# Layer-1 q/k staging through one shared buffer with a copied transposed q, and the weight matmuls reordered so the low-part products come last

A Trainium2 kernel in raw Bass, reviewed for correctness before it was run.

## The reference

~~~python
import jax, jax.numpy as jnp
from jax import lax
import numpy as np
D_MODEL = 2048
BATCH = 1
SEQ = 256
DEPTH = 2
CHUNK = 64
RMS_EPS = 1e-6
A_HEAD_DIM = 64
A_HEADS = (D_MODEL // 2) // A_HEAD_DIM
A_KV_HEADS = A_HEADS // 4
A_Q_PER_KV = A_HEADS // A_KV_HEADS
A_WIDTH = A_HEADS * A_HEAD_DIM
A_KV_WIDTH = A_KV_HEADS * A_HEAD_DIM
WINDOW = 128
WIN_CHUNKS = WINDOW // CHUNK
BAND = WIN_CHUNKS * CHUNK
GMLP_BLOCK = 128
B_GROUP_DIM = 128
B_GROUPS = (D_MODEL // 2) // B_GROUP_DIM
B_WIDTH = B_GROUPS * B_GROUP_DIM
HYB_IN_WIDTH = A_WIDTH + 2 * A_KV_WIDTH + 2 * B_WIDTH
HYB_MIX_WIDTH = A_WIDTH + B_WIDTH
C_HEAD_DIM = 128
C_HEADS = D_MODEL // C_HEAD_DIM
C_WIDTH = C_HEADS * C_HEAD_DIM
SB_QBLOCK = 128
FFN_HIDDEN = ((8 * D_MODEL // 3 + 255) // 256) * 256
N_EVEN = (DEPTH + 1) // 2
N_ODD = DEPTH // 2
kernel_name = "hybrid_swa_gmlp_stickbreaking_encoder"
def rms_norm(x, w):
    xf = x.astype(jnp.float32)
    y = xf * lax.rsqrt(jnp.mean(xf * xf, axis=-1, keepdims=True) + RMS_EPS)
    return (y * w.astype(jnp.float32)).astype(x.dtype)
def alibi_slopes(n_heads):
    return jnp.asarray(2.0 ** (-8.0 * np.arange(1, n_heads + 1) / n_heads), dtype=jnp.float32)
def sliding_window_sink_attention(q, k, v, q_norm_w, k_norm_w, sinks):
    b, s = q.shape[0], q.shape[1]
    nc = s // CHUNK
    qf = rms_norm(q, q_norm_w).astype(jnp.float32) * (A_HEAD_DIM ** -0.5)
    kf = rms_norm(k, k_norm_w).astype(jnp.float32)
    vf = v.astype(jnp.float32)
    qc = qf.reshape(b, nc, CHUNK, A_KV_HEADS, A_Q_PER_KV, A_HEAD_DIM)
    def band(t):
        tc = t.reshape(b, nc, CHUNK, A_KV_HEADS, A_HEAD_DIM)
        tp = jnp.pad(tc, ((0, 0), (WIN_CHUNKS - 1, 0), (0, 0), (0, 0), (0, 0)))
        return jnp.concatenate([tp[:, o:o + nc] for o in range(WIN_CHUNKS)], axis=2)
    kb, vb = band(kf), band(vf)
    logits = jnp.einsum('bnqhgd,bnkhd->bnhgqk', qc, kb)
    qi = jnp.arange(CHUNK)
    ki = jnp.arange(BAND)
    dist = jnp.abs(qi[:, None] - ki[None, :] + (WIN_CHUNKS - 1) * CHUNK).astype(jnp.float32)
    slopes = alibi_slopes(A_HEADS).reshape(A_KV_HEADS, A_Q_PER_KV, 1, 1)
    key_pos = (jnp.arange(nc)[:, None] - (WIN_CHUNKS - 1)) * CHUNK + ki[None, :]
    valid = (key_pos >= 0)[:, None, None, None, :]
    logits = jnp.where(valid, logits - slopes * dist, -jnp.inf)
    sink = sinks.astype(jnp.float32).reshape(A_KV_HEADS, A_Q_PER_KV, 1, 1)
    m = jnp.maximum(jnp.max(logits, axis=-1, keepdims=True), sink)
    p = jnp.exp(logits - m)
    probs = p / (jnp.sum(p, axis=-1, keepdims=True) + jnp.exp(sink - m))
    o = jnp.einsum('bnhgqk,bnkhd->bnqhgd', probs, vb)
    return o.reshape(b, s, A_WIDTH)
def spatial_gating(u, g, gate_norm_w, w_spatial, b_spatial):
    b, s = u.shape[0], u.shape[1]
    nb = s // GMLP_BLOCK
    u = jax.nn.gelu(u).reshape(b, nb, GMLP_BLOCK, B_GROUPS, B_GROUP_DIM)
    g = rms_norm(jax.nn.gelu(g).reshape(b, s, B_GROUPS, B_GROUP_DIM), gate_norm_w)
    g = g.reshape(b, nb, GMLP_BLOCK, B_GROUPS, B_GROUP_DIM)
    idx = jnp.arange(GMLP_BLOCK) // CHUNK
    chunk_causal = idx[None, :] <= idx[:, None]
    ws = jnp.where(chunk_causal[None], w_spatial, 0.0).astype(g.dtype)
    gate = jnp.einsum('gij,bnjgc->bnigc', ws, g) + b_spatial.T.astype(g.dtype)[:, :, None]
    return (u * gate).reshape(b, s, B_WIDTH)
def stick_breaking_attention(q, k, v):
    b, s = q.shape[0], q.shape[1]
    qf = q.astype(jnp.float32) * (C_HEAD_DIM ** -0.5)
    kf = k.astype(jnp.float32)
    vf = v.astype(jnp.float32)
    outs = []
    for i in range(s // SB_QBLOCK):
        q0, q1 = i * SB_QBLOCK, (i + 1) * SB_QBLOCK
        z = jnp.einsum('bqhd,bkhd->bhqk', qf[:, q0:q1], kf[:, :q1])
        mask = (q0 + jnp.arange(SB_QBLOCK))[:, None] > jnp.arange(q1)[None, :]
        log_beta = jax.nn.log_sigmoid(z)
        log_keep = jnp.where(mask, jax.nn.log_sigmoid(-z), 0.0)
        later = lax.cumsum(log_keep, axis=3, reverse=True) - log_keep
        w = jnp.where(mask, jnp.exp(log_beta + later), 0.0)
        outs.append(jnp.einsum('bhqk,bkhd->bqhd', w, vf[:, :q1]))
    return jnp.concatenate(outs, axis=1).reshape(b, s, C_WIDTH)
def swiglu(h, w_gate, w_up, w_down):
    return (jax.nn.silu(h @ w_gate) * (h @ w_up)) @ w_down
def setup_inputs(seed: int = 0) -> dict:
    key = jax.random.key(seed)
    ks = jax.random.split(key, 20)
    nrm = lambda k, shape, scale: jax.random.normal(k, shape, jnp.float32) * scale
    return {
        "x": nrm(ks[0], (BATCH, SEQ, D_MODEL), 1.0),
        "mixer_norm_w": 1.0 + nrm(ks[1], (DEPTH, D_MODEL), 0.02),
        "ffn_norm_w": 1.0 + nrm(ks[2], (DEPTH, D_MODEL), 0.02),
        "w_ffn_gate": nrm(ks[3], (DEPTH, D_MODEL, FFN_HIDDEN), D_MODEL ** -0.5),
        "w_ffn_up": nrm(ks[4], (DEPTH, D_MODEL, FFN_HIDDEN), D_MODEL ** -0.5),
        "w_ffn_down": nrm(ks[5], (DEPTH, FFN_HIDDEN, D_MODEL), FFN_HIDDEN ** -0.5),
        "hyb_w_in": nrm(ks[6], (N_EVEN, D_MODEL, HYB_IN_WIDTH), D_MODEL ** -0.5),
        "hyb_q_norm_w": 1.0 + nrm(ks[7], (N_EVEN, A_HEAD_DIM), 0.02),
        "hyb_k_norm_w": 1.0 + nrm(ks[8], (N_EVEN, A_HEAD_DIM), 0.02),
        "hyb_sinks": nrm(ks[9], (N_EVEN, A_HEADS), 0.5),
        "hyb_gate_norm_w": 1.0 + nrm(ks[10], (N_EVEN, B_GROUPS, B_GROUP_DIM), 0.02),
        "hyb_w_spatial": nrm(ks[11], (N_EVEN, B_GROUPS, GMLP_BLOCK, GMLP_BLOCK), GMLP_BLOCK ** -0.5),
        "hyb_b_spatial": 1.0 + nrm(ks[12], (N_EVEN, B_GROUPS, GMLP_BLOCK), 0.02),
        "hyb_w_out": nrm(ks[13], (N_EVEN, HYB_MIX_WIDTH, D_MODEL), HYB_MIX_WIDTH ** -0.5),
        "sb_w_qkv": nrm(ks[14], (N_ODD, D_MODEL, 3 * C_WIDTH), D_MODEL ** -0.5),
        "sb_w_out": nrm(ks[15], (N_ODD, C_WIDTH, D_MODEL), C_WIDTH ** -0.5),
    }
def reference(x, mixer_norm_w, ffn_norm_w, w_ffn_gate, w_ffn_up, w_ffn_down,
              hyb_w_in, hyb_q_norm_w, hyb_k_norm_w, hyb_sinks, hyb_gate_norm_w,
              hyb_w_spatial, hyb_b_spatial, hyb_w_out, sb_w_qkv, sb_w_out):
    b, s, _ = x.shape
    a_split = [A_WIDTH, A_WIDTH + A_KV_WIDTH, A_WIDTH + 2 * A_KV_WIDTH,
               A_WIDTH + 2 * A_KV_WIDTH + B_WIDTH]
    for layer in range(DEPTH):
        j = layer // 2
        h = rms_norm(x, mixer_norm_w[layer])
        if layer % 2 == 0:
            proj = h @ hyb_w_in[j]
            q, k, v, u, g = jnp.split(proj, a_split, axis=-1)
            q = q.reshape(b, s, A_HEADS, A_HEAD_DIM)
            k = k.reshape(b, s, A_KV_HEADS, A_HEAD_DIM)
            v = v.reshape(b, s, A_KV_HEADS, A_HEAD_DIM)
            attn = sliding_window_sink_attention(q, k, v, hyb_q_norm_w[j], hyb_k_norm_w[j], hyb_sinks[j])
            sgu = spatial_gating(u, g, hyb_gate_norm_w[j], hyb_w_spatial[j], hyb_b_spatial[j])
            mixed = jnp.concatenate([attn.astype(x.dtype), sgu.astype(x.dtype)], axis=-1) @ hyb_w_out[j]
        else:
            qkv = (h @ sb_w_qkv[j]).reshape(b, s, 3, C_HEADS, C_HEAD_DIM)
            o = stick_breaking_attention(qkv[:, :, 0], qkv[:, :, 1], qkv[:, :, 2])
            mixed = o.astype(x.dtype) @ sb_w_out[j]
        x = x + mixed
        h = rms_norm(x, ffn_norm_w[layer])
        x = x + swiglu(h, w_ffn_gate[layer], w_ffn_up[layer], w_ffn_down[layer])
    return x
_drawn_inputs = setup_inputs
def setup_inputs(seed=0):
    import zlib
    import numpy as np
    out = dict(_drawn_inputs(seed))
    spreads = {}
    factors = {'mixer_norm_w': 2.754,
     'ffn_norm_w': 3.141,
     'hyb_q_norm_w': 8.0,
     'hyb_k_norm_w': 8.0,
     'hyb_sinks': 7.168,
     'hyb_gate_norm_w': 7.041,
     'hyb_b_spatial': 6.128}
    for name, (base, spread) in spreads.items():
        noise = np.random.default_rng([zlib.crc32(name.encode()), seed]).standard_normal(out[name].shape)
        drawn = base * np.exp(spread * noise) if base else spread * noise
        out[name] = __import__('jax').numpy.asarray(drawn.astype(out[name].dtype))
    for name, factor in factors.items():
        out[name] = (out[name] * factor).astype(out[name].dtype)
    return out
~~~

## The kernel before

This version passed the check below.

Parts that the change does not touch are left out, as marked.

~~~python
from contextlib import ExitStack
import numpy as np
import concourse.bass as bass
import concourse.mybir as mybir
from concourse.alu_op_type import AluOpType as ALU
F32 = mybir.dt.float32
F32R = mybir.dt.float32r
ACTF = mybir.ActivationFunctionType
AX = mybir.AxisListType
P = 128
SEQ = 256
D = 2048
TT = SEQ // P
KT = D // P
CH = 512
FFN = 5632
FK = FFN // P
EPS = 1e-6
A_DIM, A_HEADS, A_KV = 64, 16, 4
A_PER = A_HEADS // A_KV
A_W, A_KVW = A_HEADS * A_DIM, A_KV * A_DIM
CHUNK = 64
B_GROUPS, B_DIM = 8, 128
B_W = B_GROUPS * B_DIM
C_DIM, C_HEADS = 128, 16
GRP = CH // P
BLK = 32
QUARTERS = P // BLK
PARTS = [4, 4, 3]
FEED_FORWARD = [ph for n, part in enumerate(PARTS) for ph in (("up", part, 2, KT, n), ("down", 1, D // CH, 4 * part, n))]
PHASES = [
    ("in", 1, 7, KT, 0), ("out", 1, D // CH, KT, 0), *FEED_FORWARD,
    ("qkv", 4, 3, KT, 0), ("out", 1, D // CH, KT, 0), *FEED_FORWARD,
]
LAYER1 = len(PHASES) // 2
RING = 4
UNIT = 4
XT_PIECES = [0, 2, 4, 6, 8, 12, KT]
PIECE_AT = {0: 0, 1: 1, 2: 2, 3: 3, 4: 4, 6: 5}
WARM_UP = 14
AHEAD = 2
FOLD_LAG = 6
Z_LAG = 6
class Half:
    def __init__(self, index, s, c, k0, last_k):
        self.index, self.s, self.c, self.k0 = index, s, c, k0
        self.unit, self.part = index // 2, index % 2
        self.slot, self.raw_slot = index % RING, index // 2 % RING
        self.opens, self.closes = k0 == 0, k0 + 2 == last_k
class Iteration:
    def __init__(self, ph, i, base, chunk0):
        self.ph, self.i, self.base = ph, i, base
        units = [(c, k) for c in range(ph.chunks) for k in range(0, ph.tiles, UNIT)]
        self.paired = ph.name in ("out", "down") or ph.name in ("up", "qkv") and i == 0 and ph.part == 0
        if self.paired:
            late = ph.tiles - UNIT
# ... lines 57 to 61 left out
    def last_half(self, c):
        return self.base + self.ends[c] - 1
    def pair(self, c):
        return (self.chunk0 + c) % 2
    def fold_at(self, c):
        return self.ends[c] + (2 if self.paired and c == 1 and self.ph.name != "up" else 0)
    def z_at(self):
        return self.fold_at(1) + Z_LAG
class Phase:
# ... lines 71 to 87 left out
    def turn(self, i, k=0):
        return self.turn0 + i * self.turns + k
    def fold(self, i):
        return self.fold0 + i
def make_phases():
    out, sums, taken = [], [0] * 6, [0, 0]
    for n in range(len(PHASES)):
        ph = Phase(n, tuple(sums), taken)
        out.append(ph)
        for k, more in enumerate((ph.adds, ph.renews, ph.count if ph.name == "up" else 0, 0 if ph.adds else ph.count * ph.chunks,
                                  ph.count * ph.turns, ph.folds)):
            sums[k] += int(more)
    return out
PH = make_phases()
ITERATIONS = [it for ph in PH for it in ph.iterations]
HALVES = [(it, h) for it in ITERATIONS for h in it.halves]
CHUNKS = [(it, c) for it in ITERATIONS for c in range(it.ph.chunks)]
FOLDS = [(it.ph.name != "qkv", it.i) for it in ITERATIONS if it.ph.folds
         for c in ([1] if it.ph.name == "up" else range(2) if it.ph.name == "qkv" else range(it.ph.chunks))]
def splits(F):
    return sum(split for split, _ in FOLDS[:F])
def running(g):
    return [(it, g - it.base) for it in ITERATIONS if 0 <= g - it.base < it.slots + 16]
BLOCKS = 2 * A_KV
BLOCK0 = 22
IN_END = PH[0].iterations[0].slots
def block_start(n):
    return BLOCK0 + 4 * n
IN_TURNS = sorted(
    [(15, "k"), (21, "q0"), (29, "q1"), (45, "gate0"), (50, "mix0"), (IN_END + 1, "gate1"), (IN_END + 4, "mix1")]
# ... lines 118 to 120 left out
IN_TURN = {name: k for k, (_, name) in enumerate(IN_TURNS)}
ROOT = {name: n for n, name in enumerate(["x", "k", "q0", "q1", "g0", "g1", "ffn0", "mix1", "ffn1"])}
SLOPES = [float(np.float32(2.0 ** (-8.0 * (h + 1) / A_HEADS))) for h in range(A_HEADS)]
def roots_per(name):
    return {"x": TT, "k": TT * A_KV, "q0": TT * 8, "q1": TT * 8, "g0": TT * GRP, "g1": TT * GRP}.get(name, TT)
LOG_EXP_SET = 6
RENEWALS = [(1, "ffn0"), (2, "mix1"), (3, "ffn1")]
RESIDUALS = sum(ph.name in ("out", "down") for ph in PH)
# ... lines 129 to 132 left out
def build(nc, x, xT, normw, w_gate, w_up, w_down, w_in, qkw, sinks, gnw, ws, bs, w_out0, w_qkv, w_out1,
          ident, dist, tri, strict, out):
    es = ExitStack()
    with es:
        def sem(name):
            return es.enter_context(nc.semaphore(name))
        def sb(name, shape, dt=F32, ctx=None):
            return (ctx or es).enter_context(nc.sbuf_tensor(name, shape, dt))
# ... lines 141 to 174 left out
        with ExitStack() as c0:
# ... lines 176 to 180 left out
            wsT = sb("wsT", [P, B_GROUPS, P], F32, c0)
            gnw_sb = sb("gnw_sb", [P, B_W], F32, c0)
            dist_sb = sb("dist_sb", [P, 3 * P], F32, c0)
            with ExitStack() as c1:
                xT_raw = sb("xT_raw", [P, KT, SEQ], F32, c1)
            att = sb("att", [P, 2, A_PER * SEQ], F32, c0)
            gs = sb("gs", [P, TT, CH], F32, c0)
            us = sb("us", [P, TT, CH], F32, c0)
            pT = sb("pT", [P, 2, CH], F32, c0)
        with ExitStack() as c2:
            hid = sb("hid", [P, TT, CH], F32, c2)
        with ExitStack() as c3:
            qk1 = sb("qk1", [P, 2, TT, CH], F32, c3)
            v1 = sb("v1", [P, TT, CH], F32, c3)
            kT1 = sb("kT1", [P, GRP, SEQ], F32, c3)
            zs = sb("zs", [P, 2, 2, 3 * P], F32, c3)
            soft = sb("soft", [P, 2, 2, 3 * P], F32, c3)
            soft_hi = sb("soft_hi", [P, 2, 2, 3 * P], F32R, c3)
            soft_lo = sb("soft_lo", [P, 2, 2, 3 * P], F32R, c3)
            work = sb("work", [P, 2, 2, 3 * P], F32, c3)
        acc = es.enter_context(nc.psum_tensor("acc", [P, 2, TT, CH], F32))
        turn = es.enter_context(nc.psum_tensor("turn", [P, 2 * CH], F32))
        zb = es.enter_context(nc.psum_tensor("zb", [P, 2 * CH], F32))
        xt_squares = [kv[:, :, :].rearrange("p a b -> p (a b)"), k2[:, :, :, :, :].rearrange("p a b c d -> p (a b c d)"),
                      v2[:, :, :, :, :].rearrange("p a b c d -> p (a b c d)"), kT[:, :, :].rearrange("p a b -> p (a b)")]
        xt_landed = [sem(f"xt_landed{q}") for q in range(len(XT_PIECES) - 1)]
        first_landed = [sem(f"first_landed{u}") for u in range(2)]
# ... lines 208 to 222 left out
        x_added = sem("x_added")
        fold_done, fold_out, fold_landed, fold_hi, fold_lo = (sem(n) for n in ("fold_done", "fold_out", "fold_landed", "fold_hi", "fold_lo"))
        squared = sem("squared")
        root_var, root_log, root_y = sem("root_var"), sem("root_log"), sem("root_y")
        dve_chain = sem("dve_chain")
        scale_ready = sem("scale_ready")
        a_squared = sem("a_squared")
        k_ready, v_ready, q_ready = sem("k_ready"), sem("v_ready"), sem("q_ready")
        logits_done, logits_read = sem("logits_done"), sem("logits_read")
        top_ready, exp_done, p_ready = sem("top_ready"), sem("exp_done"), sem("p_ready")
        g_gelu, g_ready = sem("g_gelu"), sem("g_ready")
        u_gelu, mix_ready = sem("u_gelu"), sem("mix_ready")
        silu_done = sem("silu_done")
        z_done, z_copied, z_abs, z_exp, z_log = (sem(n) for n in ("z_done", "z_copied", "z_abs", "z_exp", "z_log"))
        soft_made, soft_ready, soft_rounded, soft_split = (sem(n) for n in ("soft_made", "soft_ready", "soft_rounded", "soft_split"))
        sum_done, diff_ready = sem("sum_done"), sem("diff_ready")
        masks_rounded = sem("masks_rounded")
        k1_copied = sem("k1_copied")
        w_exp, w_ready = sem("w_exp"), sem("w_ready")
        stored, last_stored = sem("stored"), sem("last_stored")
        SMALL = [(ident_sb[:], ident), (tri_sb[:], tri), (strict_sb[:], strict), (dist_sb[:], dist),
                 (sinks_sb[:], sinks), (bs_sb[:], bs), (qkw_sb[:, 0:2], qkw), (gnw_sb[:], gnw),
                 (wsT[0:CHUNK], ws[0:CHUNK]), (wsT[CHUNK:P, :, CHUNK:P], ws[CHUNK:P, :, CHUNK:P])]
        def f32(ap):
            return ap.bitcast(F32)
        def lhs(ph):
            return (m_hi, m_lo) if ph.name in ("out", "down") else (xT_hi, xT_lo)
        u_col, g_col = A_W + 2 * A_KVW, A_W + 2 * A_KVW + B_W
        IN_COLS = [A_W, 0, CH, g_col, u_col, g_col + CH, u_col + CH]
        def weights(ph, i, c):
# ... lines 253 to 266 left out
        blocks = nc.dram_tensor("blocks", (TT, P, CH), F32, kind="Internal").ap()
        def by_tile(ap):
            return ap.rearrange("p k (a t) -> p k a t", t=BLK)
        def spread_tiles(F):
            return spread[:, F % 2, :, :, :].rearrange("p t q (k b) -> p k (t q) b", k=GRP)
        block = es.enter_context(nc.Block())
        @block.sync
        def _(sp):
            def load_x(piece):
                k0, k1 = XT_PIECES[piece:piece + 2]
                sp.dma_start(xT_raw[:, k0:k1, :], xT[:, k0:k1, :]).then_inc(xt_landed[piece], 16)
            def unit(it, h):
                ph, u = it.ph, h.unit
# ... lines 280 to 289 left out
                if u >= RING:
                    sp.wait_ge(lo_ready, 2 * (u - RING) + 2)
                sp.dma_start(raw[:, h.raw_slot, :, :], src).then_inc(raw_landed[h.raw_slot], 16)
            for it, h in HALVES:
# ... lines 294 to 300 left out
        def _(pool):
            nc.gpsimd.memset(ones_sb[:], 1.0).then_inc(cleared, 1)
            pool.wait_ge(cleared, 1)
            nc.gpsimd.memset(wsT[CHUNK:P, :, 0:CHUNK], 0.0).then_inc(cleared, 1)
            pool.wait_ge(hi_ready, 9)
            for dst, src in SMALL:
                pool.dma_start(dst, src).then_inc(small_landed, 16)
            def bounce(F):
                pool.wait_ge(fold_done, F + 1)
                pool.dma_start(blocks.rearrange("t p n -> p t n"), folded[:, :, :]).then_inc(fold_out, 16)
                pool.wait_ge(fold_out, 16 * F + 16)
                if F >= 2:
                    split, g = FOLDS[F - 2]
                    if split:
                        pool.wait_ge(fold_lo, splits(F - 2) + 1)
                    else:
                        pool.wait_ge(z_done, 2 * g + 2)
                for b in range(QUARTERS):
                    pool.dma_start(spread[b * BLK:(b + 1) * BLK, F % 2, :, :, :].rearrange("j t a r -> j (t a) r"),
                                   blocks[:, :, b * P:(b + 1) * P].rearrange("t (a j) r -> j (t a) r", a=QUARTERS)).then_inc(fold_landed, 16)
                pool.wait_ge(fold_landed, 16 * QUARTERS * (F + 1))
            for F in range(len(FOLDS)):
                bounce(F)
            base = 2 * (D // CH) * (RESIDUALS - 1)
            for c in range(D // CH - 1):
                pool.wait_ge(x_added, base + 2 * c + 2)
                pool.dma_start(out.rearrange("(t p) d -> p t d", p=P)[:, :, c * CH:(c + 1) * CH],
                               x_sb[:, :, c * CH:(c + 1) * CH]).then_inc(stored, 16)
            pool.wait_ge(stored, 16 * (D // CH - 1))
        @block.scalar
        def _(act):
# ... lines 332 to 337 left out
            def other_table():
                loaded[0] = None
            act.dma_start(normw_sb[:], normw).then_inc(nw_landed, 16)
            log_and_exp()
            def half(it, h):
                if h.index in PIECE_AT:
                    piece = PIECE_AT[h.index]
                    act.wait_ge(xt_landed[piece], 16)
                    if piece == 0:
                        act.wait_ge(nw_landed, 16)
                    for k in range(*XT_PIECES[piece:piece + 2]):
                        ins = nc.scalar.activation(xT_hi[:, k, :], xT_raw[:, k, :], ACTF.Copy, scale=normw_sb[:, 0, k:k + 1])
                    ins.then_inc(xt_hi, 1)
                if h.index in (0, 2):
                    act.wait_ge(first_landed[h.unit], 16)
                elif h.part == 0 or h.index in (1, 3):
                    act.wait_ge(raw_landed[h.raw_slot], 16 * (h.unit // RING + 1))
                if h.index >= RING:
                    act.wait_ge(products_done, 2 * (h.index - RING) + 2)
                nc.scalar.activation(w_hi[:, h.slot, :, :], raw[:, h.raw_slot, 2 * h.part:2 * h.part + 2, :], ACTF.Copy).then_inc(hi_ready, 1)
            def take_hi(K, dst, src, scale=None):
                act.wait_ge(turned, K + 1)
                for n, (d, s) in enumerate(zip(dst, src)):
                    if scale is None:
# ... lines 362 to 364 left out
                ins.then_inc(act_took, 1)
            def fold_take_hi(F, dst, src, scale=None):
                act.wait_ge(fold_landed, 16 * QUARTERS * (F + 1))
                for n, (d, s) in enumerate(zip(dst, src)):
                    if scale is None:
# ... lines 370 to 373 left out
            def take_root(name):
                r, n = ROOT[name], roots_per(name)
                log_and_exp()
                act.wait_ge(root_var, r + 1)
                nc.scalar.activation(log[:, 0:n], var[:, 0:n], ACTF.Ln).then_inc(root_log, 1)
                act.wait_ge(root_log, r + 1)
                nc.scalar.activation(root[:, 0:n], log[:, 0:n], ACTF.Exp, scale=-0.5).then_inc(root_y, 1)
            def residual(it, t):
                before, row, name = residual_of(it.ph)
                if row is None:
                    return
                for c in range(it.ph.chunks):
                    if t == it.ends[c]:
                        for tt in range(TT):
                            act.wait_ge(x_added, 2 * (before * (D // CH) + c) + tt + 1)
                            nc.scalar.activation(zb[:, tt * CH:(tt + 1) * CH], x_sb[:, tt, c * CH:(c + 1) * CH], ACTF.Square,
                                                 accum_out=squares[:, tt, c:c + 1]).then_inc(squared, 1)
                    if t == it.fold_at(c) + FOLD_LAG:
                        F = it.ph.fold(c)
# ... lines 393 to 397 left out
            def in_work(t):
                ph = PH[0]
                if 3 <= t <= 6:
                    nc.scalar.activation(xt_squares[t - 3], xT_raw[:, 4 * t - 12:4 * t - 8, :].rearrange("p k t -> p (k t)"),
                                         ACTF.Square).then_inc(xt_squared, 1)
                if t == 9:
                    take_root("x")
                if t == 12:
                    act.wait_ge(acc_read, 2)
                    nc.scalar.activation(sq[:, :, 0:A_KVW], kv[:, :, 0:A_KVW], ACTF.Square).then_inc(a_squared, 1)
                    take_root("k")
                if t == 16:
                    nc.scalar.activation(tri_r[:, :], tri_sb[:, :], ACTF.Copy)
                    nc.scalar.activation(ones_r[:, :], ones_sb[:, :], ACTF.Copy).then_inc(masks_rounded, 1)
                if t == 13:
                    for tt in range(TT):
# ... lines 414 to 417 left out
                if t == 15:
                    act.wait_ge(scale_ready, 1)
                    take_hi(ph.turn(0, IN_TURN["k"]), [kT[:, 0:2, :].rearrange("p h t -> p (h t)")], [turn[:, 0:CH]], [qkw_sb[:, 1:2]])
                for b in range(2):
                    if t == 17 + 8 * b:
                        act.wait_ge(acc_read, 2 * (b + 1) + 2)
                        nc.scalar.activation(sq[:, :, :], qs[:, :, :], ACTF.Square).then_inc(a_squared, 1)
                    if t == 18 + 8 * b:
                        take_root(f"q{b}")
# ... lines 427 to 429 left out
                for b in range(2):
                    o = 16 * b
                    if t == 33 + o:
                        act.wait_ge(acc_read, 2 * (3 + 2 * b) + 2)
                        nc.scalar.activation(gs[:, :, :], gs[:, :, :], ACTF.Gelu_apprx_tanh).then_inc(g_gelu, 1)
                        other_table()
                    if t == 34 + o:
                        act.wait_ge(g_gelu, b + 1)
                        nc.scalar.activation(sq[:, :, :], gs[:, :, :], ACTF.Square).then_inc(a_squared, 1)
                    if t == 35 + o:
                        take_root(f"g{b}")
                    if t == 41 + o:
                        act.wait_ge(acc_read, 2 * (4 + 2 * b) + 2)
                        nc.scalar.activation(us[:, :, :], us[:, :, :], ACTF.Gelu_apprx_tanh).then_inc(u_gelu, 1)
                        other_table()
                    if t == (45, 58)[b]:
                        K = ph.turn(0, IN_TURN[f"gate{b}"])
                        act.wait_ge(turned, K + 1)
                        for g in range(GRP):
                            ins = nc.scalar.activation(sq[:, 1, g * P:(g + 1) * P], turn[:, CH + g * P:CH + (g + 1) * P],
# ... lines 450 to 454 left out
                for n in range(BLOCKS):
                    s, g, T = block_start(n), n // 2, n % 2
                    W = P * (T + 1)
                    if t == s + 2:
                        log_and_exp()
                        act.wait_ge(top_ready, n + 1)
                        for j in range(A_PER):
                            a = att[:, n % 2, j * W:(j + 1) * W]
                            nc.scalar.activation(a, a, ACTF.Exp, bias=neg_top[:, j:j + 1], accum_out=sums[:, j:j + 1])
                        nc.scalar.activation(sink_e[:, :], sink_e[:, :], ACTF.Exp).then_inc(exp_done, 1)
                    if t == s + 5:
                        w = CH if T else CH // 2
# ... lines 467 to 472 left out
            def up_work(it, t):
                ph, i = it.ph, it.i
                if t == it.ends[0] + 1:
                    act.wait_ge(acc_read, 2 * ph.chunk(i, 0) + 2)
                    nc.scalar.activation(hid[:, :, :], hid[:, :, :], ACTF.Silu).then_inc(silu_done, 1)
                    other_table()
                if t == it.fold_at(1) + FOLD_LAG:
                    F = ph.fold(i)
                    fold_take_hi(F, [by_tile(m_hi[:, 4 * i:4 * i + 4, :])], [spread_tiles(F)])
            def qkv_work(it, t):
                ph, g = it.ph, it.i
                zt = it.z_at()
                if t == zt - 1:
                    F = ph.fold(2 * g + 1)
                    act.wait_ge(fold_landed, 16 * QUARTERS * (F + 1))
                    nc.scalar.activation(by_tile(kT1[:, :, :]), spread_tiles(F), ACTF.Copy).then_inc(k1_copied, 1)
                zv = zb[:, :].rearrange("p (h c) -> p h c", h=2)[:, :, 0:3 * P]
                for p in range(2):
                    n = 2 * g + p
                    if t == zt + p:
                        act.wait_ge(z_done, n + 1)
                        nc.scalar.activation(zs[:, p], zv, ACTF.Copy).then_inc(z_copied, 1)
                    if t == zt + 1 + 2 * p:
                        act.wait_ge(z_copied, n + 1)
                        nc.scalar.activation(work[:, p], zs[:, p], ACTF.Abs).then_inc(z_abs, 1)
                    if t == zt + 2 + p:
                        act.wait_ge(z_abs, n + 1)
                        nc.scalar.activation(work[:, p], work[:, p], ACTF.Exp, scale=-1.0).then_inc(z_exp, 1)
                    if t == zt + 2 + 3 * p:
                        act.wait_ge(z_exp, n + 1)
                        nc.scalar.activation(work[:, p], work[:, p], ACTF.Ln, bias=1.0).then_inc(z_log, 1)
                    if t == zt + 4 + 3 * p:
                        act.wait_ge(soft_ready, n + 1)
                        nc.scalar.activation(soft_hi[:, p], soft[:, p], ACTF.Copy).then_inc(soft_rounded, 1)
                    if t == zt + 6 + 3 * p:
                        act.wait_ge(diff_ready, n + 1)
                        nc.scalar.activation(work[:, p], work[:, p], ACTF.Exp).then_inc(w_exp, 1)
                    if t == zt + 8 + 3 * p:
                        take_hi(ph.turn(g, p), [m_hi[:, slice(4 * g + 2 * p, 4 * g + 2 * p + 2), :]],
# ... lines 512 to 521 left out
            for it, h in HALVES:
                half(it, h)
                if h.index == 16:
                    act.dma_start(x_sb[:], x.rearrange("(t p) d -> p t d", p=P)).then_inc(x_landed, 16)
                for work_of in running(h.index - AHEAD):
                    between(*work_of)
        @block.vector
        def _(dve):
# ... lines 530 to 534 left out
            def half(it, h):
                if h.index in PIECE_AT:
# ... lines 537 to 541 left out
                    ins.then_inc(xt_lo, 1)
                dve.wait_ge(hi_ready, h.index + 1)
                nc.vector.tensor_tensor(w_lo[:, h.slot, :, :], raw[:, h.raw_slot, 2 * h.part:2 * h.part + 2, :],
                                        f32(w_hi[:, h.slot, :, :]), ALU.subtract).then_inc(lo_ready, 1)
            def evacuate(it, c, dst, const=None):
                for tt in range(TT):
                    dve.wait_ge(products_done, 2 * it.last_half(c) + tt + 1)
# ... lines 549 to 554 left out
            def give_var(name, sums_in, width):
# ... lines 556 to 562 left out
                nc.vector.tensor_scalar(var[:, 0:n], var[:, 0:n], 1.0 / width, EPS, ALU.mult, ALU.add).then_inc(root_var, 1)
            def refine(name, dst=None):
                n = roots_per(name)
                y, v, w = root[:, 0:n], var[:, 0:n], step[:, 0:n]
# ... lines 567 to 570 left out
                link(nc.vector.tensor_tensor(y if dst is None else dst, y, w, ALU.mult))
            def take_lo(K, dst, src, hi, scale=None):
                dve.wait_ge(act_took, K + 1)
                for n, (d, s, h) in enumerate(zip(dst, src, hi)):
# ... lines 575 to 578 left out
                ins.then_inc(dve_took, 1)
            def fold(F, src):
                dve.wait_ge(fold_out, 16 * F)
                for tt in range(TT):
                    ins = nc.vector.transpose(folded[:, tt, :].rearrange("p (b k t) -> p b k t", b=QUARTERS, k=GRP),
                                              src[:, tt, :].rearrange("p (k b j) -> p b k j", k=GRP, b=QUARTERS))
                ins.then_inc(fold_done, 1)
            def fold_take_lo(F, dst, src, hi, scale=None):
                dve.wait_ge(fold_hi, splits(F) + 1)
                for n, (d, s, h) in enumerate(zip(dst, src, hi)):
# ... lines 589 to 592 left out
                ins.then_inc(fold_lo, 1)
            def take(K, dst, src, scale=None):
                dve.wait_ge(turned, K + 1)
                if scale is None:
                    nc.vector.tensor_copy(dst, src).then_inc(dve_took, 1)
                else:
                    nc.vector.tensor_scalar(dst, src, scale, None, ALU.mult).then_inc(dve_took, 1)
            def leave(it, c):
                ph, i = it.ph, it.i
                if ph.name == "in":
                    if c == 1:
                        dve.wait_ge(v_ready, 1)
                    evacuate(it, c, [kv, qs, qs, gs, us, gs, us][c])
                elif ph.name == "qkv":
                    if c == 0:
                        evacuate(it, c, qk1[:, 0], C_DIM ** -0.5)
                    else:
                        evacuate(it, c, (qk1[:, 1], v1)[c - 1])
                elif ph.name == "up":
                    if c == 0:
                        evacuate(it, c, hid)
                        return
                    dve.wait_ge(silu_done, ph.up0 + i + 1)
                    for tt in range(TT):
                        dve.wait_ge(products_done, 2 * it.last_half(1) + tt + 1)
                        nc.vector.scalar_tensor_tensor(out=hid[:, tt, :], in0=acc[:, it.pair(1), tt, :], scalar=rstd[:, tt:tt + 1],
                                                       in1=hid[:, tt, :], op0=ALU.mult, op1=ALU.mult).then_inc(acc_read, 1)
                else:
                    if ph.before == 0:
                        dve.wait_ge(x_landed, 16)
# ... lines 623 to 625 left out
                    for tt in range(TT):
                        dve.wait_ge(products_done, 2 * it.last_half(c) + tt + 1)
                        xs = x_sb[:, tt, c * CH:(c + 1) * CH]
                        nc.vector.tensor_tensor(xs, acc[:, it.pair(c), tt, :], xs, ALU.add).then_inc(x_added, 1)
            def residual(it, t):
                before, row, name = residual_of(it.ph)
                if row is None:
                    return
                for c in range(it.ph.chunks):
# ... lines 635 to 637 left out
                    if t == it.fold_at(c) + FOLD_LAG:
                        F = it.ph.fold(c)
# ... lines 640 to 648 left out
            def in_work(t):
# ... lines 650 to 724 left out
                for n in range(BLOCKS):
                    s, g, T = block_start(n), n // 2, n % 2
                    W = P * (T + 1)
# ... lines 728 to 753 left out
                    if t == s + 6:
                        o4 = turn[:, 0:CH].rearrange("p (k o t) -> p k o t", k=2, o=2)
                        at = [(slice(o * 64, o * 64 + 64), slice(2 * g, 2 * g + 2), slice(T * P, (T + 1) * P)) for o in range(2)]
                        take_lo(ph.turn(0, IN_TURN[f"o{n}"]), [m_lo[w] for w in at],
                                [o4[o * 64:o * 64 + 64, :, o, :] for o in range(2)], [m_hi[w] for w in at])
            def up_work(it, t):
                ph, i = it.ph, it.i
                if t == it.fold_at(1):
                    dve.wait_ge(acc_read, 2 * ph.chunk(i, 1) + 2)
                    fold(ph.fold(i), hid)
                if t == it.fold_at(1) + FOLD_LAG:
                    F, hi = ph.fold(i), by_tile(m_hi[:, 4 * i:4 * i + 4, :])
                    fold_take_lo(F, [by_tile(m_lo[:, 4 * i:4 * i + 4, :])], [spread_tiles(F)], [hi])
            def qkv_work(it, t):
                ph, g = it.ph, it.i
                for c in range(2):
                    if t == it.fold_at(c):
                        dve.wait_ge(acc_read, 2 * ph.chunk(g, c) + 2)
                        fold(ph.fold(2 * g + c), qk1[:, c])
                zt = it.z_at()
                zv = zb[:, :].rearrange("p (h c) -> p h c", h=2)[:, :, 0:3 * P]
                for p in range(2):
                    n = 2 * g + p
                    if t == zt + 3 + 3 * p:
                        dve.wait_ge(z_log, n + 1)
                        nc.vector.scalar_tensor_tensor(out=soft[:, p], in0=zs[:, p], scalar=0.0, in1=work[:, p],
                                                       op0=ALU.max, op1=ALU.add).then_inc(soft_made, 1)
                        dve.wait_ge(soft_made, n + 1)
                        for h in range(2):
                            d = diagonal(soft[:, p, h])
                            ins = nc.vector.tensor_tensor(d, d, strict_sb[:, :].unsqueeze(1).to_broadcast([P, 2, P]), ALU.mult)
                        ins.then_inc(soft_ready, 1)
                    if t == zt + 4 + 3 * p:
                        dve.wait_ge(soft_rounded, n + 1)
                        nc.vector.tensor_tensor(soft_lo[:, p], soft[:, p], f32(soft_hi[:, p]), ALU.subtract).then_inc(soft_split, 1)
# ... lines 789 to 824 left out
        def _(pe):
            def stationary_ready(it, h):
# ... lines 827 to 832 left out
                if n == 1:
                    name = f"o{h.k0 + 1}" if h.k0 < 8 else f"mix{(h.k0 - 8) // 4}"
                    pe.wait_ge(dve_took, prev.turn(0, IN_TURN[name]) + 1)
                elif prev.name == "qkv":
                    pe.wait_ge(dve_took, prev.turn(h.k0 // 4, h.k0 // 2 % 2) + 1)
                elif prev.folds:
                    pe.wait_ge(fold_lo, splits(prev.fold(h.k0 // 4)) + 1)
            def half(it, h):
                ph = it.ph
                hi, lo = lhs(ph)
                if it.i == 0 and h.c == 0:
                    stationary_ready(it, h)
                pe.wait_ge(lo_ready, h.index + 1)
                for tt in range(TT):
                    if h.opens and it.chunk0 + h.c >= 2:
                        pe.wait_ge(*evacuated(*CHUNKS[it.chunk0 + h.c - 2], tt))
                    dst = acc[:, it.pair(h.c), tt, :]
                    for k in range(2):
                        at = slice(tt * P, (tt + 1) * P)
                        xh, xl = hi[:, h.k0 + k, at], lo[:, h.k0 + k, at]
                        wh, wl = w_hi[:, h.slot, k, :], w_lo[:, h.slot, k, :]
                        nc.tensor.matmul(dst, xh, wh, start=h.opens and k == 0, stop=False)
                        nc.tensor.matmul(dst, xh, wl, start=False, stop=False)
                        ins = nc.tensor.matmul(dst, xl, wh, start=False, stop=h.closes and k == 1)
                    ins.then_inc(products_done, 1)
            def turn_free(K):
                if K == 0:
                    return
                pe.wait_ge(act_took, K)
                pe.wait_ge(dve_took, K)
            def turn_tiles(K, tiles):
                turn_free(K)
                for at, src in tiles:
                    ins = nc.tensor.transpose(turn[:, at:at + P], src, ident_sb[:, :])
                ins.then_inc(turned, 1)
            def turn_chunk(K, src):
                turn_tiles(K, [(k * SEQ + tt * P, src[:, tt, k * P:(k + 1) * P]) for k in range(4) for tt in range(TT)])
            def in_work(t):
                ph = PH[0]
# ... lines 872 to 900 left out
                for n in range(BLOCKS):
                    s, g, T = block_start(n), n // 2, n % 2
                    W = P * (T + 1)
                    if t == s:
                        K = ph.turn(0, IN_TURN["q0" if g < 2 else "q1"]) + 1
# ... lines 906 to 922 left out
                    if t == s + 6:
                        pe.wait_ge(v_ready, 1)
                        turn_free(ph.turn(0, IN_TURN[f"o{n}"]))
                        for k in range(T + 1):
                            ins = nc.tensor.matmul(turn[:, 0:CH], v2[:, k, g].rearrange("p o d -> p (o d)"), pT[:, k, :],
                                                   start=k == 0, stop=k == T)
                        ins.then_inc(turned, 1)
            def qkv_work(it, t):
                ph, g = it.ph, it.i
                zt = it.z_at()
                for p in range(2):
                    n = 2 * g + p
                    if t == zt + p:
                        pe.wait_ge(k1_copied, g + 1)
                        if p:
                            pe.wait_ge(z_copied, n)
                        elif g:
                            pe.wait_ge(diff_ready, n)
                        for h in range(2):
                            kh = kT1[:, 2 * p + h, :]
                            qh = spread[:, ph.fold(2 * g) % 2, :, :, (2 * p + h) * BLK:(2 * p + h + 1) * BLK]
                            nc.tensor.matmul(zb[:, h * CH:h * CH + SEQ].rearrange("p (t a b) -> p t a b", t=TT, a=QUARTERS),
                                             kh[:, 0:P], qh, start=True, stop=True)
                            ins = nc.tensor.matmul(zb[:, h * CH + SEQ:h * CH + SEQ + P].rearrange("p (a b) -> p a b", a=QUARTERS),
                                                   kh[:, P:], qh[:, 1], start=True, stop=True)
                        ins.then_inc(z_done, 1)
                    if t == zt + 5 + 3 * p:
                        if g == 0:
                            pe.wait_ge(masks_rounded, 1)
                        pe.wait_ge(soft_split, n + 1)
                        if p:
                            pe.wait_ge(diff_ready, n)
                        else:
                            pe.wait_ge(z_copied, n + 2)
                        for h in range(2):
                            z = zb[:, h * CH:h * CH + 3 * P]
                            nc.tensor.matmul(z, tri_r[:, :], soft_hi[:, p, h, :], start=True, stop=False)
                            nc.tensor.matmul(z, tri_r[:, :], soft_lo[:, p, h, :], start=False, stop=False)
                            nc.tensor.matmul(z[:, P:2 * P], ones_r[:, :], soft_hi[:, p, h, 2 * P:], start=False, stop=False)
                            ins = nc.tensor.matmul(z[:, P:2 * P], ones_r[:, :], soft_lo[:, p, h, 2 * P:], start=False, stop=True)
                        ins.then_inc(sum_done, 1)
                    if t == zt + 8 + 3 * p:
# ... lines 965 to 999 left out
def kernel(x, mixer_norm_w, ffn_norm_w, w_ffn_gate, w_ffn_up, w_ffn_down, hyb_w_in, hyb_q_norm_w, hyb_k_norm_w,
# ... lines 1001 to 1024 left out
    aps = {n: nc.dram_tensor(f"in_{n}", a.shape, mybir.dt.from_np(a.dtype), kind="ExternalInput").ap() for n, a in arrays.items()}
    out = nc.dram_tensor("out_0", (SEQ, D), F32, kind="ExternalOutput").ap()
# ... lines 1027 to 1030 left out
~~~

## The change

The change lets the PE start each half's matmuls as soon as the rounded high part of the weights is ready. It issues both products that use `w_hi` first, and waits for the low part only before the third product. In the stick-breaking layer, transposed q is now copied out of `spread` into `qT1`, as k already was into `kT1`, so the score matmuls read plain contiguous tiles and the bounce ring is freed earlier. q and k then share one staging buffer `qk1`, which pays for `qT1` in SBUF, and the score work moves one slot later.

~~~diff
--- before.py
+++ after.py
@@ -39,9 +39,9 @@
 PIECE_AT = {0: 0, 1: 1, 2: 2, 3: 3, 4: 4, 6: 5}
 WARM_UP = 14
 AHEAD = 2
 FOLD_LAG = 6
-Z_LAG = 6
+Z_LAG = 7
 class Half:
     def __init__(self, index, s, c, k0, last_k):
         self.index, self.s, self.c, self.k0 = index, s, c, k0
         self.unit, self.part = index // 2, index % 2
@@ -101,9 +101,9 @@
 PH = make_phases()
 ITERATIONS = [it for ph in PH for it in ph.iterations]
 HALVES = [(it, h) for it in ITERATIONS for h in it.halves]
 CHUNKS = [(it, c) for it in ITERATIONS for c in range(it.ph.chunks)]
-FOLDS = [(it.ph.name != "qkv", it.i) for it in ITERATIONS if it.ph.folds
+FOLDS = [(it.ph.name != "qkv", 2 * it.i + c + 1) for it in ITERATIONS if it.ph.folds
          for c in ([1] if it.ph.name == "up" else range(2) if it.ph.name == "qkv" else range(it.ph.chunks))]
 def splits(F):
     return sum(split for split, _ in FOLDS[:F])
 def running(g):
@@ -189,10 +189,11 @@
             pT = sb("pT", [P, 2, CH], F32, c0)
         with ExitStack() as c2:
             hid = sb("hid", [P, TT, CH], F32, c2)
         with ExitStack() as c3:
-            qk1 = sb("qk1", [P, 2, TT, CH], F32, c3)
+            qk1 = sb("qk1", [P, TT, CH], F32, c3)
             v1 = sb("v1", [P, TT, CH], F32, c3)
+            qT1 = sb("qT1", [P, GRP, SEQ], F32, c3)
             kT1 = sb("kT1", [P, GRP, SEQ], F32, c3)
             zs = sb("zs", [P, 2, 2, 3 * P], F32, c3)
             soft = sb("soft", [P, 2, 2, 3 * P], F32, c3)
             soft_hi = sb("soft_hi", [P, 2, 2, 3 * P], F32R, c3)
@@ -236,9 +237,9 @@
         z_done, z_copied, z_abs, z_exp, z_log = (sem(n) for n in ("z_done", "z_copied", "z_abs", "z_exp", "z_log"))
         soft_made, soft_ready, soft_rounded, soft_split = (sem(n) for n in ("soft_made", "soft_ready", "soft_rounded", "soft_split"))
         sum_done, diff_ready = sem("sum_done"), sem("diff_ready")
         masks_rounded = sem("masks_rounded")
-        k1_copied = sem("k1_copied")
+        qk_copied = sem("qk_copied")
         w_exp, w_ready = sem("w_exp"), sem("w_ready")
         stored, last_stored = sem("stored"), sem("last_stored")
         SMALL = [(ident_sb[:], ident), (tri_sb[:], tri), (strict_sb[:], strict), (dist_sb[:], dist),
                  (sinks_sb[:], sinks), (bs_sb[:], bs), (qkw_sb[:, 0:2], qkw), (gnw_sb[:], gnw),
@@ -313,9 +314,9 @@
                     split, g = FOLDS[F - 2]
                     if split:
                         pool.wait_ge(fold_lo, splits(F - 2) + 1)
                     else:
-                        pool.wait_ge(z_done, 2 * g + 2)
+                        pool.wait_ge(qk_copied, g)
                 for b in range(QUARTERS):
                     pool.dma_start(spread[b * BLK:(b + 1) * BLK, F % 2, :, :, :].rearrange("j t a r -> j (t a) r"),
                                    blocks[:, :, b * P:(b + 1) * P].rearrange("t (a j) r -> j (t a) r", a=QUARTERS)).then_inc(fold_landed, 16)
                 pool.wait_ge(fold_landed, 16 * QUARTERS * (F + 1))
@@ -481,12 +482,13 @@
                     fold_take_hi(F, [by_tile(m_hi[:, 4 * i:4 * i + 4, :])], [spread_tiles(F)])
             def qkv_work(it, t):
                 ph, g = it.ph, it.i
                 zt = it.z_at()
-                if t == zt - 1:
-                    F = ph.fold(2 * g + 1)
-                    act.wait_ge(fold_landed, 16 * QUARTERS * (F + 1))
-                    nc.scalar.activation(by_tile(kT1[:, :, :]), spread_tiles(F), ACTF.Copy).then_inc(k1_copied, 1)
+                for c in range(2):
+                    if t == it.fold_at(c) + FOLD_LAG + 2 * (1 - c):
+                        F = ph.fold(2 * g + c)
+                        act.wait_ge(fold_landed, 16 * QUARTERS * (F + 1))
+                        nc.scalar.activation(by_tile((qT1, kT1)[c][:, :, :]), spread_tiles(F), ACTF.Copy).then_inc(qk_copied, 1)
                 zv = zb[:, :].rearrange("p (h c) -> p h c", h=2)[:, :, 0:3 * P]
                 for p in range(2):
                     n = 2 * g + p
                     if t == zt + p:
@@ -604,11 +606,11 @@
                         dve.wait_ge(v_ready, 1)
                     evacuate(it, c, [kv, qs, qs, gs, us, gs, us][c])
                 elif ph.name == "qkv":
                     if c == 0:
-                        evacuate(it, c, qk1[:, 0], C_DIM ** -0.5)
+                        evacuate(it, c, qk1, C_DIM ** -0.5)
                     else:
-                        evacuate(it, c, (qk1[:, 1], v1)[c - 1])
+                        evacuate(it, c, (qk1, v1)[c - 1])
                 elif ph.name == "up":
                     if c == 0:
                         evacuate(it, c, hid)
                         return
@@ -768,9 +770,9 @@
                 ph, g = it.ph, it.i
                 for c in range(2):
                     if t == it.fold_at(c):
                         dve.wait_ge(acc_read, 2 * ph.chunk(g, c) + 2)
-                        fold(ph.fold(2 * g + c), qk1[:, c])
+                        fold(ph.fold(2 * g + c), qk1)
                 zt = it.z_at()
                 zv = zb[:, :].rearrange("p (h c) -> p h c", h=2)[:, :, 0:3 * P]
                 for p in range(2):
                     n = 2 * g + p
@@ -841,20 +843,22 @@
                 ph = it.ph
                 hi, lo = lhs(ph)
                 if it.i == 0 and h.c == 0:
                     stationary_ready(it, h)
-                pe.wait_ge(lo_ready, h.index + 1)
+                pe.wait_ge(hi_ready, h.index + 1)
                 for tt in range(TT):
                     if h.opens and it.chunk0 + h.c >= 2:
                         pe.wait_ge(*evacuated(*CHUNKS[it.chunk0 + h.c - 2], tt))
-                    dst = acc[:, it.pair(h.c), tt, :]
+                    dst, at = acc[:, it.pair(h.c), tt, :], slice(tt * P, (tt + 1) * P)
                     for k in range(2):
-                        at = slice(tt * P, (tt + 1) * P)
-                        xh, xl = hi[:, h.k0 + k, at], lo[:, h.k0 + k, at]
-                        wh, wl = w_hi[:, h.slot, k, :], w_lo[:, h.slot, k, :]
-                        nc.tensor.matmul(dst, xh, wh, start=h.opens and k == 0, stop=False)
-                        nc.tensor.matmul(dst, xh, wl, start=False, stop=False)
-                        ins = nc.tensor.matmul(dst, xl, wh, start=False, stop=h.closes and k == 1)
+                        wh = w_hi[:, h.slot, k, :]
+                        nc.tensor.matmul(dst, hi[:, h.k0 + k, at], wh, start=h.opens and k == 0, stop=False)
+                        nc.tensor.matmul(dst, lo[:, h.k0 + k, at], wh, start=False, stop=False)
+                pe.wait_ge(lo_ready, h.index + 1)
+                for tt in range(TT):
+                    dst, at = acc[:, it.pair(h.c), tt, :], slice(tt * P, (tt + 1) * P)
+                    for k in range(2):
+                        ins = nc.tensor.matmul(dst, hi[:, h.k0 + k, at], w_lo[:, h.slot, k, :], start=False, stop=h.closes and k == 1)
                     ins.then_inc(products_done, 1)
             def turn_free(K):
                 if K == 0:
                     return
@@ -932,20 +936,17 @@
                 zt = it.z_at()
                 for p in range(2):
                     n = 2 * g + p
                     if t == zt + p:
-                        pe.wait_ge(k1_copied, g + 1)
+                        pe.wait_ge(qk_copied, 2 * g + 2)
                         if p:
                             pe.wait_ge(z_copied, n)
                         elif g:
                             pe.wait_ge(diff_ready, n)
                         for h in range(2):
-                            kh = kT1[:, 2 * p + h, :]
-                            qh = spread[:, ph.fold(2 * g) % 2, :, :, (2 * p + h) * BLK:(2 * p + h + 1) * BLK]
-                            nc.tensor.matmul(zb[:, h * CH:h * CH + SEQ].rearrange("p (t a b) -> p t a b", t=TT, a=QUARTERS),
-                                             kh[:, 0:P], qh, start=True, stop=True)
-                            ins = nc.tensor.matmul(zb[:, h * CH + SEQ:h * CH + SEQ + P].rearrange("p (a b) -> p a b", a=QUARTERS),
-                                                   kh[:, P:], qh[:, 1], start=True, stop=True)
+                            kh, qh = kT1[:, 2 * p + h, :], qT1[:, 2 * p + h, :]
+                            nc.tensor.matmul(zb[:, h * CH:h * CH + SEQ], kh[:, 0:P], qh[:, :], start=True, stop=True)
+                            ins = nc.tensor.matmul(zb[:, h * CH + SEQ:h * CH + SEQ + P], kh[:, P:], qh[:, P:], start=True, stop=True)
                         ins.then_inc(z_done, 1)
                     if t == zt + 5 + 3 * p:
                         if g == 0:
                             pe.wait_ge(masks_rounded, 1)
~~~

## The check

The check is the build for the chip, then a run in the instruction-level simulator with its race detector on. The run must end, and the outputs must be finite and agree with the reference within bounds. The ways it can end:

A. it passes
B. a data race: two accesses to the same memory (SBUF, PSUM or DRAM) that nothing orders, a PSUM bank conflict among them
C. a semaphore race: a wait that different increments can meet, or an increment or clear that is not ordered with a wait and can change what the wait sees
D. deadlock or hang: instructions wait on each other for ever, whether the build finds the cycle, the simulator stops, or the run times out
E. NaN or inf turns up in an output or on the way
F. wrong values: finite, but they differ from the reference by more than the check allows
G. a read of memory that was never written or still holds another tile's data, or an access out of bounds
H. the build refuses the kernel: no space, an operand or instruction that the hardware rules do not allow, or a check of the builder such as low-precision accumulation
I. the chip stops the program with an error

## The review, before the run

**Split wait in PE `half`.** The first loop reads `w_hi`, `hi` and `lo`.
- `w_hi` is covered by `pe.wait_ge(hi_ready, h.index + 1)`, one increment per half. ACT rewrites a slot only after `products_done` reaches `2 * (h.index - RING) + 2`.
- `lo` of the activations used to be covered by `lo_ready` as well in most halves. It now rests on `stationary_ready` wherever the preceding half's `lo_ready` does not cover it. The visible branches wait for `dve_took` or `fold_lo`, both DVE low-part signals.
- The branch for phase 0 is hidden. Its length fits a wait on `xt_lo` per piece, and `xt_lo` has no other evident consumer.
- `w_lo` is read only after `lo_ready`.

**PSUM groups.** `acc[:, pair, tt, :]` is 512 fp32, exactly one bank. The groups that are open at once lie in different banks, so `start` in one cannot clear another (the Trainium skill's PSUM page). `stop` and `products_done` sit on the last low-part matmul of each `tt`, still two increments per half. `evacuate` at `2 * last_half + tt + 1` therefore still means that bank is final. The three products are unchanged; only the summation order moves.

**`qk_copied` counts.** ACT copies q at `fold_at(0) + 8` and k at `fold_at(1) + 6`.
- Later iterations: slots 16 and 22, with `z_at` at 23.
- First iteration, if the paired order ends chunks at 14 and 16: slots 22 and 24, with `z_at` at 25.
- The order is always q then k, so the count after (g, c) is 2g+c+1, which is what `FOLDS` stores. PE waits for 2g+2.

**`spread` ring.** The bounce for F waits for the consumer of F-2. q1 needs `qk_copied` 1, k1 needs 2, and the first two folds of the out phase need 7 and 8. PE no longer reads `spread`, so ACT's completion is enough. Split entries still use `fold_lo` and ignore the second field.

**`qT1`/`kT1` reuse.** ACT writes q(g+1) at about slot 40 of g. ACT has already waited for `z_done` 2g+2 in order to copy `zs`, so PE's reads are finished.

**Layout of q.** `by_tile` and `spread_tiles` map token = t·128 + q·32 + b, the same order as the old `"p (t a b) -> p t a b"` output. `qh[:, P:]` equals the old `qh[:, 1]`. Dtype stays F32 and `qT1` is fully written.

**SBUF.** `qk1` shrinks from 8 to 4 KiB per partition and `qT1` adds 4 KiB. `zs` and everything after it keep their offsets. The new aliases are with tensors finished long before.

**Z_LAG 7.** For g=3 the last take is at 23+11 = 34, slot 10 of the out phase and inside the 40-slot window. If `late` defers k0=12 and 14, PE meets them at halves 12 and 13. ACT reaches that take after its half 12, which needs only products of half 8, so there is no cycle. The Square writes to `zb` come at slot 14, after ACT has waited for the last `diff_ready`.

**Least trusted: `qk1` shared by q and k.** DVE reads q in `fold` and then overwrites it in the evacuation of k. In the first iteration these are about two slots apart, and no semaphore reports the fold's completion to DVE before the overwrite. In the old version the next fold's `fold_out` wait happened to cover this. Both accesses are on VectorE, whose queue is strict FIFO, and this is a write after a read. The hazard the skill's VectorE page measures is a same-engine read after write, and that one is guarded by `dve.wait_ge(acc_read, ...)` before each fold. `folded` itself is guarded by `fold_out`. A detector that demanded a semaphore even for this order would report it; in-order execution makes the data safe.

Chances: A 78%, B 11%, C 1%, D 3%, E 1%, F 3%, G 1%, H 2%, I 0%.

Forecast: A

## The result

The version failed with a data race.

~~~text
RaceCondition: Single-core race (core 0)
WRITE(qk1) without proper synchronization with prior op READ(qk1) which is DVE instruction #759, but this WRITE is only synchronized with DVE instructions through #757.
Prior Instruction I-5062 : DVE StreamTranspose wait:S[fold_out]>=304 out=[dt.float32@folded_set:[[1024, 128], [1, 512]]] in=[dt.float32@qk1_set:[[1024, 128], [32, 4], [128, 4], [1, 32]]] 
Current Instruction I-5067 : DVE TensorScalarPtr wait:S[products_done]>=735 out=[dt.float32@qk1_set:[[1024, 128], [1, 512]]] in=[dt.float32@acc_set:[[2048, 128], [1, 512]], dt.float32@rstd_set:[[2, 128], [1, 1]]] op0=AluOpType.mult reverse0=False op1=AluOpType.bypass reverse1=False apply_transpose=False is_tensor_scalar_addr=False is_scalar_tensor_tensor=False is_tensor_tensor_scan=False negate_second_output=False  update:S[acc_read]++1
~~~

## The repair

A later version passed the same check. Against the failing version:

~~~diff
--- before.py
+++ after.py
@@ -603,18 +603,20 @@
                 ph, i = it.ph, it.i
                 if ph.name == "in":
                     if c == 1:
                         dve.wait_ge(v_ready, 1)
                     evacuate(it, c, [kv, qs, qs, gs, us, gs, us][c])
                 elif ph.name == "qkv":
                     if c == 0:
                         evacuate(it, c, qk1, C_DIM ** -0.5)
                     else:
+                        if c == 1:
+                            dve.wait_ge(fold_done, ph.fold(2 * i) + 1)
                         evacuate(it, c, (qk1, v1)[c - 1])
                 elif ph.name == "up":
                     if c == 0:
                         evacuate(it, c, hid)
                         return
                     dve.wait_ge(silu_done, ph.up0 + i + 1)
                     for tt in range(TT):
                         dve.wait_ge(products_done, 2 * it.last_half(1) + tt + 1)
                         nc.vector.scalar_tensor_tensor(out=hid[:, tt, :], in0=acc[:, it.pair(1), tt, :], scalar=rstd[:, tt:tt + 1],
~~~

## Why

**The fault.** q and k of one trip now share the staging tile `qk1`. VectorE transposes q out of it in `fold(ph.fold(2 * g + c), qk1)` with c = 0. It then overwrites the tile with k in `evacuate(it, c, (qk1, v1)[c - 1])` with c = 1. No wait before the second access proves that the first has finished.

**Placing the message.**
- `wait:S[fold_out]>=304` is 16 × 19, so F = 19. The folds before qkv are 4 for the first out phase, 4 + 4 + 3 for up and 4 for the last down, 19 in all. The `ffn0` and `mix1` entries of `RENEWALS` fit those two residual phases; the lookup itself is in lines not printed. F = 19 is therefore the q fold of trip g = 0.
- That instruction shows no `fold_done` update, so it is the first of the two transposes, tt = 0.
- `products_done>=735` is 2 × 367 + 0 + 1, so tt = 0 and the last half is 367. The halves before qkv are 56 + 32 + 96 + 96 + 72 = 352, so the chunk ends at slot 16 of trip 0. That is the k chunk.

The pair is thus a read of `qk1[:, 0, :]` by the q fold and the write of k into the same bytes.

**Why nothing covers it.** `fold_done` is raised by the second transpose, and the only visible waiter is Pool. The wait shown on the k evacuation is for PE's products through half 367. PE waits for `lo_ready` of those halves, which proves VectorE's own `w_lo` work only up to half 367.

In trip 0 the two chunks are paired, so q ends shortly before slot 16. If VectorE also runs `AHEAD` halves behind, as ScalarE's loop does, its `w_lo` subtraction for half 367 precedes the q fold in its program. The products then prove nothing about the fold. This agrees with "only synchronized with DVE instructions through #757" against a read at #759.

In an unpaired trip q ends at slot 8 and k at slot 16. Several `w_lo` subtractions fall between, and `products_done` carries their completion back. By this argument only trip 0 is exposed; that was not run, since the message stops at the first case.

**Why the earlier version passed.** `qk1[:, 0]` and `qk1[:, 1]` were separate. Before a part was rewritten, a later fold had waited for `fold_out`, which follows `fold_done` of the earlier fold. The reverse reuse, q of trip g+1 over k of trip g, is still covered. VectorE's wait for `z_log` at `zt + 3` rests on `z_done`, then `qk_copied`, `fold_landed` and `fold_done` of the k fold, and it comes before q of the next trip ends.

**The repair.** Its two lines are `if c == 1:` and `dve.wait_ge(fold_done, ph.fold(2 * i) + 1)`. For trip 0 the wait is for 20, the value raised by the second transpose of F = 19. The detector's "through #757" counts a prefix of the engine's instructions, so the first transpose is covered too. The fold precedes the wait on the same engine, so no cycle arises.

This is a real ordering of the two accesses, not a rearrangement that hides them. Nothing else was altered. The changed `Z_LAG`, `qk_copied`, `FOLDS`, `qT1` and PE product order therefore did not have to change for the check to pass.

**Not settled.** The message does not say which instruction #757 is. The run also does not show whether the data would have come out wrong.

## On a chip

Nothing shown demonstrates harm on a chip. The Trainium skill's TensorE page gives VectorE a strict FIFO queue, and the stale data that its VectorE page reports is a same-engine read after a write, whereas this is a write after a read with at least the second transpose between. Harm looks unlikely, but no page promises this order without a semaphore.

## The review in hindsight

The review found the exact place and named the cause: "no semaphore reports the fold's completion to DVE before the overwrite". It even placed the pair in the first iteration, about two slots apart. It then gave B only 11% and forecast A.

"Both accesses are on VectorE, whose queue is strict FIFO, and this is a write after a read" is true as it stands. The wrong step was to take the engine's order as enough for the detector, and to leave "A detector that demanded a semaphore even for this order would report it" open instead of closing it.

The code gave a warning. This kernel makes VectorE wait on its own signals, as in `dve.wait_ge(soft_made, n + 1)` directly after the instruction that raises it, and `dve.wait_ge(acc_read, 2 * ph.chunk(g, c) + 2)` before the fold. Those guard reads after writes, so they do not prove the rule for a write after a read. They do show that program order on VectorE was not being relied upon for those reads.

The review also saw that the old `fold_out` wait covered the reuse and that the change removed that cover. With no line of code in its place, the suspicion was not closed. The other checks, on `qk_copied`, `spread`, PSUM and SBUF, agree with the repaired version passing unchanged.

## What to carry to other kernels

When two staging buffers are merged into one, list each read that must finish before the new overwrite and name the semaphore wait or explicit drain that proves it, even if reader and writer run on the same engine. This detector reported a write after a read on VectorE although program order separated the two. Check the trip with the tightest schedule: waits that cover the reuse indirectly in spaced trips may prove nothing where two chunks end almost together. Here a wait on the reader's own completion semaphore, raised by its last instruction, was the remedy that passed.
